# A change to a kernel

A Trainium2 kernel in raw Bass. Each change is traced through the code before it is run; then its result is given, and at the end why.

## The inputs

From the reference program:

~~~python
D_MODEL = 1024
BATCH = 1
SEQ = 1024
DEPTH = 2
DEC_BATCH = 8
DEC_SEQ = 1
PAST_LEN = 1024
PAGE_SIZE = 128
MIX_W = D_MODEL
POOL_W = MIX_W // 2
POOL_WINDOWS = (2, 4, 8, 16)
POOL_GROUPS = len(POOL_WINDOWS)
POOL_GC = POOL_W // POOL_GROUPS
POOL_HIST = max(POOL_WINDOWS) - 1
ATTN_W = MIX_W - POOL_W
HEAD_DIM = 64
VDIM = 2 * HEAD_DIM
N_HEADS = ATTN_W // VDIM
IN_W = POOL_W + 3 * ATTN_W
D_FF = 2816
CONV_W = 3
ROPE_THETA = 10000.0
Q_BLOCK = 128
EPS = 1e-6
kernel_name = "hymba_pool_diffattn_convffn_step"
F32 = jnp.float32
_drawn_inputs = setup_inputs
def setup_inputs(seed: int = 0) -> dict:
    key = jax.random.key(seed)
    ks = jax.random.split(key, 24)
    n = lambda i, shape: jax.random.normal(ks[i], shape, F32)
    n_pages = PAST_LEN // PAGE_SIZE
    n_used = DEC_BATCH * n_pages
    n_pool = n_used + max(1, n_used // 4)
    page_table = jax.random.permutation(ks[0], n_pool)[:n_used].reshape(DEC_BATCH, n_pages).astype(jnp.int32)
    return {
        "x_prompt": n(1, (BATCH, SEQ, D_MODEL)),
        "x_sample": n(2, (DEC_BATCH, DEC_SEQ, D_MODEL)),
        "cache_k": n(3, (DEPTH, n_pool, PAGE_SIZE, N_HEADS, VDIM)),
        "cache_v": n(4, (DEPTH, n_pool, PAGE_SIZE, N_HEADS, VDIM)),
        "state_pool": n(5, (DEPTH, DEC_BATCH, POOL_HIST, POOL_W)),
        "state_conv": n(6, (DEPTH, DEC_BATCH, CONV_W - 1, D_FF)),
        "page_table": page_table,
        "norm1_g": 1.0 + 0.02 * n(7, (DEPTH, D_MODEL)),
        "w_in": n(8, (DEPTH, D_MODEL, IN_W)) * D_MODEL ** -0.5,
        "pool_w": n(9, (DEPTH, POOL_GROUPS, POOL_GC, POOL_GC)) * POOL_GC ** -0.5,
        "pool_scale": 1.0 + 0.1 * n(10, (DEPTH, POOL_W)),
        "lam_q1": 0.1 * n(11, (DEPTH, HEAD_DIM)),
        "lam_k1": 0.1 * n(12, (DEPTH, HEAD_DIM)),
        "lam_q2": 0.1 * n(13, (DEPTH, HEAD_DIM)),
        "lam_k2": 0.1 * n(14, (DEPTH, HEAD_DIM)),
        "subln_g": 1.0 + 0.02 * n(15, (DEPTH, VDIM)),
        "w_out": n(16, (DEPTH, MIX_W, D_MODEL)) * MIX_W ** -0.5,
        "norm2_g": 1.0 + 0.02 * n(17, (DEPTH, D_MODEL)),
        "w_up": n(18, (DEPTH, D_MODEL, 2 * D_FF)) * D_MODEL ** -0.5,
        "conv_w": n(19, (DEPTH, CONV_W, D_FF)) * CONV_W ** -0.5,
        "conv_b": 0.01 * n(20, (DEPTH, D_FF)),
        "w_down": n(21, (DEPTH, D_FF, D_MODEL)) * D_FF ** -0.5,
        "final_g": 1.0 + 0.02 * n(22, (D_MODEL,)),
    }
def setup_inputs(seed=0):
    import zlib
    import numpy as np
    out = dict(_drawn_inputs(seed))
    spreads = {}
    factors = {'subln_g': 4.849, 'conv_b': 21.941, 'final_g': 8.065, 'norm2_g': 2.806}
    for name, (base, spread) in spreads.items():
        noise = np.random.default_rng([zlib.crc32(name.encode()), seed]).standard_normal(out[name].shape)
        drawn = base * np.exp(spread * noise) if base else spread * noise
        out[name] = __import__('jax').numpy.asarray(drawn.astype(out[name].dtype))
    for name, factor in factors.items():
        out[name] = (out[name] * factor).astype(out[name].dtype)
    return out
~~~

## The kernel

This version passes the check below. Parts that the changes do not touch are left out, as marked.

~~~python
import math
from contextlib import ExitStack
import numpy as np
import concourse.bass as bass
from concourse import mybir
F32 = mybir.dt.float32
F32R = mybir.dt.float32r
I32 = mybir.dt.int32
ALU = mybir.AluOpType
ACT = mybir.ActivationFunctionType
AX_X = mybir.AxisListType.X
P = 128
D_MODEL, SEQ, DEPTH, DEC_BATCH = 1024, 1024, 2, 8
PAST_LEN, PAGE_SIZE = 1024, 128
N_PAGES = PAST_LEN // PAGE_SIZE
RUN = 8
# ... lines 17 to 19 left out
N_HEADS, HEAD_DIM = 4, 64
# ... lines 21 to 25 left out
T = SEQ + DEC_BATCH
NT = 3
TW = T // NT
KC = D_MODEL // P
FC = D_FF // P
QT_N = SEQ // P
CONV_TAPS = 3
SLOTS = 3
U_HEAD = 6
# ... lines 35 to 46 stand in the diff
    g += [("s", 0, 0), ("s", 0, 1)]
# ... lines 48 to 54 stand in the diff
            t.append(("o", s - 1))
        if s == SOFTMAX_STEP:
            g.append(("soft",))
    t += [("o", QT_N - 1), ("o", QT_N)]
    g += [("wh", m) for m in range(KC)]
    return {k: n for n, k in enumerate(g)}, {k: n for n, k in enumerate(t)}
HG, HT = head_uses()
G_HEAD, T_HEAD, O_HEAD = len(HG), len(HT), QT_N + 1
# ... lines 63 to 69 left out
G_LAYER = G0_FFN + G_FFN * (FC - 1) + G_FFN - 1
assert G_LAYER % 2 == 0
T0_HEADS = 1
T0_NORM2 = T0_HEADS + T_HEAD * N_HEADS
# ... lines 74 to 79 stand in the diff
                      ("one_minus", DEPTH), ("cos", T), ("sin", T)):
    _at = sum(w for _, w in CON.values())
    CON[_name] = (_at, _width)
CON_W = sum(w for _, w in CON.values())
# ... lines 84 to 87 left out
PAR_W = sum(n for _, n in PAR.values())
def constants():
    c = np.zeros((P, CON_W), np.float32)
    def put(name, value, rows=slice(None)):
# ... lines 92 to 118 left out
def hybrid_decoder_kernel(nc, x_prompt, x_sample, cache_k, cache_v, state_pool, state_conv, page_table, norm1_g, w_in,
# ... lines 120 to 123 left out
    with ExitStack() as ctx:
        def sb(name, shape, dt=F32):
            return ctx.enter_context(nc.sbuf_tensor(name, shape, dt))
        def sem(name):
            return ctx.enter_context(nc.semaphore(name))
# ... lines 129 to 132 left out
        w_hi = sb("w_hi", [P, SLOTS, 1024], F32R)
        w_lo = sb("w_lo", [P, SLOTS, 1024], F32R)
# ... lines 135 to 137 left out
        rot = sb("rot", [P, 1168])
        bq = sb("bq", [P, T])
        qT = sb("qT", [P, T])
        kT = sb("kT", [P, T])
        v_tok = sb("v_tok", [P, QT_N, P])
        k_tok = v_tok
        mix_hi = sb("mix_hi", [P, T], F32R)
        mix_lo = sb("mix_lo", [P, T], F32R)
        a_T = sb("a_T", [P, 2, 512])
        k_page = sb("k_page", [P, 2, N_PAGES, P])
        v_page = sb("v_page", [P, 2, N_PAGES, P])
        stat = sb("stat", [P, 2, 8])
        small = sb("small", [P, 48])
# ... lines 151 to 154 left out
        v_dup = sb("v_dup", [16, P])
        lam = sb("lam", [P, 16])
        pages = sb("pages", [P, DEC_BATCH], I32)
        idx_k = sb("idx_k", [P, DEC_BATCH], I32)
        idx_v = sb("idx_v", [P, DEC_BATCH], I32)
        idx_now = sb("idx_now", [P, 1], I32)
        idx_inc = sb("idx_inc", [P, DEC_BATCH], I32)
        bank = ctx.enter_context(nc.psum_tensor("bank", [P, 8, 512], F32))
        t_bank = bank[:, 6, :]
        o_bank = bank[:, 7, :]
        p_bank = bank[:, 2, :]
        s_bank = bank[:, 5, :]
        table_in, params_in, lam_in_s, pages_in = sem("table_in"), sem("params_in"), sem("lam_landed"), sem("pages_in")
# ... lines 168 to 174 stand in the diff
        g_full, g_free = [sem("group0_full"), sem("group1_full")], [sem("group0_free"), sem("group1_free")]
        t_full, t_free = sem("tbank_full"), sem("tbank_free")
        p_full, p_free = sem("pbank_full"), sem("pbank_free")
        o_full, o_free = sem("obank_full"), sem("obank_free")
        w_hi_done, w_lo_done = sem("w_hi_done"), sem("w_lo_done")
        sq_done, acc_done, y_done, hi_done = sem("sq_done"), sem("acc_done"), sem("y_done"), sem("act_hi_done")
        lo_pool, lo_dve = sem("act_lo_pool"), sem("act_lo_dve")
        pool_d, roped, diag_done = sem("pool_d_done"), sem("roped"), sem("diag_done")
        y_hi_done, k_mul, k_red = sem("pool_y_hi_done"), sem("k_multiplied"), sem("k_reduced")
        att_bias, att_a, att_sq, mix_hi_done = sem("att_bias"), sem("att_weights"), sem("att_squares"), sem("mix_hi_done")
        idx_ready, idx_step = sem("idx_ready"), sem("idx_step")
        att_rms, pool_step, norm_diag, norm_rs = sem("att_rms"), sem("pool_step"), sem("norm_diag"), sem("norm_rs")
        soft_bias, soft_sel, v_used = sem("soft_bias"), sem("soft_sel"), sem("v_used")
        taps0, conv_done, silu_done, g_hi_done, g_lo_done = (sem("tap2_done"), sem("conv_done"), sem("silu_done"),
                                                             sem("gate_hi_done"), sem("gate_lo_done"))
        dve_step, act_step, lam_sum, lam_exp = sem("dve_step"), sem("act_step"), sem("lam_sum"), sem("lam_exp")
        def c_(name, rows=slice(None)):
            a, w = CON[name]
            return con[rows, a:a + w]
        def sl(n, width):
            return slice(n, n + width) if isinstance(n, int) else bass.ds(n, width)
        def c_at(name, n, width=1, rows=slice(None)):
            a, _ = CON[name]
            return con[rows, sl(n + a, width)]
        def p_at(name, layer, n, width=1):
# ... lines 200 to 205 stand in the diff
            return bank[:, 3 * p:3 * p + 3, 0:TW]
        def tiles(ap):
            return ap.rearrange("p (a b) -> p a b", a=NT)
        sq_ring = [scratch[:, i * T:(i + 1) * T] for i in range(3)]
        ue, pool_a, pool_b = scratch[:, 0:1167], scratch[:, 1167:2334], rot[:, 0:1167]
        pool_dd = scratch[:, 1167:1167 + T]
        v_T = rot[:, 0:T]
        ext, conv_c = scratch[:, 0:1050], scratch[:, 1050:2098]
        ext_tail = ext[:, 1024:1050]
        gate = rot[:, 0:T]
        spread = rot[:, 0:512].rearrange("p (j b a) -> p j b a", j=N_PAGES, b=8)
        o_norm = rot[:, 512:768].rearrange("p (s d) -> p s d", s=2)
        junk = rot[:, 768:896]
        s_score = rot[:, T + 8:T + 136].rearrange("p (c b j) -> p c b j", c=2, b=8)
        u_out, us_out, ks_out, conv_out = (rows_out[0:POOL_HIST, :], rows_out[32:40, :], rows_out[64:72, :],
                                           rows_out[96:122, :])
        lam_in = a_T[:, 0, :].rearrange("p (n d) -> p n d", n=4)
        soft = bq[0:16, 0:1025]
# ... lines 224 to 227 left out
        sel8, diag8 = small[0:16, 24:32], small[0:16, 32:40]
# ... lines 229 to 240 left out
        def full(eng, u):
            eng.wait_ge(g_full[u[0]], u[1] + 1)
        def released(eng, u):
            eng.wait_ge(g_free[u[0]], u[1] + 2)
# ... lines 245 to 328 left out
        def _(pool):
            for l in range(DEPTH):
                pool.dma_start(pool_new_sample[l, :, 0:POOL_HIST - 1, :], state_pool[l, :, 1:POOL_HIST, :]
                               ).then_inc(pool_copy, 16)
            def split_lo(n, slot):
                pool.wait_ge(w_hi_done, n + 1)
                pool.tensor_tensor(w_lo[:, slot, :], w_raw[:, slot, :], w_hi[:, slot, :].bitcast(F32), ALU.subtract
                                   ).then_inc(w_lo_done, 1)
            pool.memset(junk[:, :], 0.0).then_inc(w_lo_done, W_CREDIT)
            pool.wait_ge(w_lo_done, W_CREDIT)
            neghalf = c_("neghalf")
            IDX_STEPS = 2 * DEC_BATCH + 2
            pool.wait_ge(idx_ready, 1)
            def norm_lo(ni, t_use):
# ... lines 343 to 347 left out
            def norm_rms(ni, t_use):
                pool.wait_ge(t_free, t_use + 2)
# ... lines 350 to 356 stand in the diff
                pool.wait_ge(pool_step, it * O_HEAD + s + 1)
                pool.tensor_tensor(ss, ss, neghalf[0:rows], ALU.pow).then_inc(att_rms, 1)
            with pool.Fori(0, DEPTH) as l:
                n0 = l * U_LAYER
                split_lo(n0, 0)
                split_lo(n0 + 1, 1)
                norm_lo(l * 2, l * T_LAYER)
                with pool.Fori(0, N_HEADS) as h:
                    it = l * N_HEADS + h
                    n = l * U_LAYER + h * U_HEAD
                    def k_product(b):
                        pool.wait_ge(k_in[b % 2], (it * 4 + b // 2 + 1) * 16)
# ... lines 369 to 372 left out
                    def index_step(out, in0, in1):
                        nonlocal steps
# ... lines 375 to 390 stand in the diff
                    v_load(1)
                    split_lo(n + 2, 2)
                    split_lo(n + 3, 0)
                    split_lo(n + 4, 1)
                    released(pool, use_head(l, h, ("qb", 1)))
# ... lines 396 to 399 left out
                    for b in range(2, DEC_BATCH):
                        if b + 1 < DEC_BATCH:
                            k_load(b + 1)
                        k_product(b)
                    index_step(idx_k[:, :], idx_k[:, :], idx_inc[:, :])
# ... lines 405 to 415 stand in the diff
                f0 = l * U_LAYER + U_FFN0
                split_lo(f0 + 2, 2)
# ... lines 418 to 427 left out
        def _(act):
# ... lines 429 to 450 left out
            with act.Fori(0, DEPTH) as l:
# ... lines 452 to 454 left out
                with act.Fori(0, N_HEADS) as h:
# ... lines 456 to 479 left out
                    act.activation(u_out[:, :], t_bank[0:POOL_HIST, 0:P], ACT.Copy).then_inc(act_step, 1)
                    act.activation(us_out[:, :], t_bank[0:8, P:2 * P], ACT.Copy).then_inc(t_free, 1)
                    act.wait_ge(t_free, ta("uout") + 2)
                    act.dma_start(pool_new_prompt[l, 0, :, bass.ds(h * P, P)], u_out[:, :]).then_inc(u_out_s, 16)
# ... lines 484 to 486 left out
                    raw(("k",), kT)
                    for n in range(2):
                        full(act, ug(("qb", n)))
# ... lines 490 to 495 stand in the diff
                                   ).then_inc(act_step, 1)
                    act.activation(tiles(v_T), grp3(ug(("v",))[0]), ACT.Copy).then_inc(g_free[ug(("v",))[0]], 1)
                    act.wait_ge(v_out_s, it * 16)
                    for r in range(2):
                        act.wait_ge(t_full, ta(("k", r)) + 1)
                        act.activation(k_tok[:, 4 * r:4 * r + 4, :], t_bank.rearrange("p (a b) -> p a b", a=4), ACT.Copy
                                       ).then_inc(t_free, 1)
                    act.wait_ge(t_free, ta(("k", 1)) + 2)
                    act.dma_start(k_new_prompt[l, 0, :, :, h, :].rearrange("t p d -> p t d"), k_tok[:, :, :]
                                  ).then_inc(k_out_s, 16)
                    act.wait_ge(t_full, ta("small") + 1)
                    act.wait_ge(small_out, it * 32)
                    act.activation(ks_out[:, :], t_bank[0:8, 0:P], ACT.Copy).then_inc(act_step, 1)
                    act.activation(v_dup[:, :], t_bank[0:16, P:2 * P], ACT.Copy).then_inc(t_free, 1)
# ... lines 510 to 518 stand in the diff
                        act.wait_ge(t_full, ta(("v", r)) + 1)
                        act.activation(v_tok[:, 4 * r:4 * r + 4, :], t_bank.rearrange("p (a b) -> p a b", a=4), ACT.Copy
                                       ).then_inc(t_free, 1)
                    act.wait_ge(t_free, ta(("v", 1)) + 2)
# ... lines 523 to 525 left out
                    def exps(s):
                        width = (ORDER[s] + 1) * P
                        for c in range(2):
                            act.wait_ge(att_bias, it * 2 * QT_N + 2 * s + c + 1)
                            p = ug(("s", s, c))[0]
                            src = bank[:, 3 * p:3 * p + 2, :].rearrange("p a b -> p (a b)")[:, 0:width]
                            act.activation(probs[s % 2][:, c, 0:width], src, ACT.Exp,
# ... lines 533 to 545 stand in the diff
                    exps(0)
                    for s in range(QT_N):
# ... lines 548 to 551 left out
                        for r, blocks in enumerate(rounds(ORDER[s])):
# ... lines 553 to 556 left out
                            else:
                                act.wait_ge(t_full, ta(("p", s)) + 1)
                                act.activation(a_T[:, 1, 0:P * len(blocks)], t_bank[:, 0:P * len(blocks)], ACT.Copy
                                               ).then_inc(t_free, 1)
                        if s + 1 < QT_N:
                            exps(s + 1)
                        if s == SOFTMAX_STEP:
                            act.wait_ge(soft_bias, it + 1)
                            p = ug(("soft",))[0]
                            act.activation(soft[:, 0:PAST_LEN],
                                           bank[0:16, 3 * p:3 * p + 2, :].rearrange("p a b -> p (a b)"), ACT.Exp,
                                           bias=soft_nb, scale=HEAD_DIM ** -0.5, accum_out=soft_l
# ... lines 569 to 578 stand in the diff
                    full(act, u)
                    act.wait_ge(t_full, t_ffn(l, c, 0) + 1)
                    act.wait_ge(conv_done, l * FC + c)
                    rows = ext[:, 1026:1050].rearrange("p (b j) -> p b j", b=8)
                    act.activation(rows[:, :, 0:2], t_bank[:, 0:16].rearrange("p (b j) -> p b j", b=8), ACT.Copy
                                   ).then_inc(t_free, 1)
# ... lines 585 to 587 left out
                    act.activation(ext[:, 2 + 2 * TW:2 + SEQ], g[:, 2, 0:TW - 8], ACT.Copy).then_inc(act_step, 1)
                    act.activation(rows[:, :, 2], g[:, 2, TW - 8:TW], ACT.Copy).then_inc(g_free[u[0]], 1)
                    released(act, u)
                    act.activation(conv_c[:, :], ext[:, 2:1050], ACT.Identity, bias=p_at("conv_b", l, c),
                                   scale=p_at("conv_w", l, c + 2 * FC)).then_inc(taps0, 1)
# ... lines 593 to 655 left out
        def _(pe):
            def wait_free(u):
                pe.wait_ge(g_free[u[0]], u[1] + 1)
            def wait_t(seq):
                pe.wait_ge(t_free, seq + 1)
            def unit_ready(n):
                pe.wait_ge(w_lo_done, n + (1 + W_CREDIT))
            def up_unit(n, slot, u, norm_index=None):
                unit_ready(n)
                wait_free(u)
                g = grp(u[0])
                for k in range(KC):
                    if norm_index is not None:
                        pe.wait_ge((lo_pool, lo_dve)[k % 2], norm_index * (KC // 2) + k // 2 + 1)
                    for n_, (w, x) in enumerate(((w_hi, act_hi), (w_hi, act_lo), (w_lo, act_hi))):
                        for t in range(NT):
                            ins = pe.matmul(g[:, t, 0:TW], w[:, slot, k * P:(k + 1) * P],
# ... lines 673 to 689 stand in the diff
                wait_free(u)
                pe.wait_ge(x_in[t % 3], 16 * (t // 3 + 1))
                rows = P if t < QT_N else 8
                g = bank[:, 3 * u[0]:3 * u[0] + 2, :].rearrange("p a b -> p (a b)")
                for k in range(KC):
                    at = 1024 * (t % 3) + k * P
                    ins = pe.transpose(g[:, k * P:k * P + rows], scratch[0:rows, at:at + P], ident[0:rows, 0:rows])
                ins.then_inc(g_full[u[0]], 1)
# ... lines 698 to 700 left out
            for l in range(DEPTH):
                ins = pe.transpose(bank[:, 3 * u[0], l * P:l * P + PAR_W], k_tok[0:PAR_W, l, :],
# ... lines 703 to 718 left out
            with pe.Fori(0, DEPTH) as l:
                norm_sum(l * 2, use_layer(l, 0), l * T_LAYER)
                with pe.Fori(0, N_HEADS) as h:
                    it = l * N_HEADS + h
                    n0 = l * U_LAYER + h * U_HEAD
                    ug = lambda name: use_head(l, h, name)
                    ta = lambda name: t_head(l, h, name)
# ... lines 726 to 731 left out
                    wait_t(ta("uout"))
                    pe.transpose(t_bank[0:POOL_HIST, 0:P], ue[:, SEQ:SEQ + POOL_HIST], ident)
                    pe.transpose(t_bank[0:8, P:2 * P], u_hist[:, :, POOL_HIST], ident).then_inc(t_full, 1)
                    up_unit(n0 + 2, 2, ug(("k",)))
                    pe.wait_ge(diag_done, it + 1)
                    for n in range(2):
                        u = ug(("qb", n))
# ... lines 739 to 757 stand in the diff
                    pe.wait_ge(pw_in, (it + 1) * 16)
                    for t in range(NT):
# ... lines 760 to 773 stand in the diff
                        for c in range(2):
                            u = ug(("s", s, c))
                            wait_free(u)
                            rows = slice(c * HEAD_DIM, (c + 1) * HEAD_DIM)
                            for n, at in enumerate(range(0, i * P, 512)):
                                w = min(512, i * P - at)
                                pe.matmul(bank[:, 3 * u[0] + n, 0:w], qT[rows, i * P:(i + 1) * P],
                                          kT[rows, at:at + w], start=True, stop=True)
                            last = bank[:, 3 * u[0] + i // 4, (i % 4) * P:(i % 4 + 1) * P]
                            pe.matmul(last, qT[rows, i * P:(i + 1) * P], kT[rows, i * P:(i + 1) * P],
# ... lines 784 to 789 stand in the diff
                        pe.wait_ge(att_a, it * QT_N + s + 1)
                        for r, blocks in enumerate(rr):
                            to = (p_bank, t_bank)[r]
                            if r == 0:
                                pe.wait_ge(p_free, it * QT_N + s)
                            else:
                                wait_t(ta(("p", s)))
                            for n, b in enumerate(blocks):
# ... lines 798 to 803 stand in the diff
                                pe.wait_ge(p_free, it * QT_N + s + 1)
                            else:
                                pe.wait_ge(t_free, ta(("p", s)) + 2)
                            for n, b in enumerate(blocks):
                                ins = pe.matmul(o_bank[:, 0:P], a_T[:, r, n * P:(n + 1) * P],
# ... lines 809 to 834 stand in the diff
                                ins = pe.matmul(t_bank[:, j * 8:j * 8 + 8], soft[:, j * P:(j + 1) * P], sel8,
                                                start=True, stop=True)
                            ins.then_inc(t_full, 1)
# ... lines 838 to 845 stand in the diff
                            pe.wait_ge(k_red, (it + 1) * DEC_BATCH + K_CREDIT)
                            for j in range(N_PAGES):
                                pe.transpose(bank[0:16, 3 * u[0] + j // 4, (j % 4) * P:(j % 4 + 1) * P],
# ... lines 849 to 861 stand in the diff
                    pe.wait_ge(sc_in, (l * FC + c + 1) * 16)
                    wait_t(t_ffn(l, c, 0))
                    pe.matmul(t_bank[:, 0:16], state_in[0:16, :], ident[0:16, 0:16], start=True, stop=True
                              ).then_inc(t_full, 1)
                def new_rows(c):
                    pe.wait_ge(taps0, l * FC + c + 1)
                    wait_t(t_ffn(l, c, 1))
                    pe.transpose(t_bank[0:26, 0:P], ext_tail, ident).then_inc(t_full, 1)
# ... lines 870 to 894 left out
        def _(dve):
# ... lines 896 to 995 left out
            def add_rows(uses, ms=range(KC)):
                for m in ms:
                    u = uses(m)
                    full(dve, u)
                    dve.tensor_tensor(tiles(resid[:, m, :]), grp3(u[0]), tiles(resid[:, m, :]), ALU.add
                                      ).then_inc(g_free[u[0]], 1)
            with dve.Fori(0, DEPTH) as l:
                norm(l * 2, use_layer(l, 0), l * T_LAYER, lambda k: p_at("norm1_g", l, k))
                with dve.Fori(0, N_HEADS) as h:
# ... lines 1005 to 1049 left out
                    def k_sum(b):
                        dve.wait_ge(k_mul, it * DEC_BATCH + b + 1)
# ... lines 1052 to 1067 stand in the diff
                            u = ug(("s", s, c))
                            full(dve, u)
                            src = bank[:, 3 * u[0]:3 * u[0] + 2, :].rearrange("p a b -> p (a b)")[:, 0:width]
                            step(dve.tensor_reduce(stat[:, s % 2, c:c + 1], src, AX_X, ALU.max))
                            dve.tensor_scalar(stat[:, s % 2, 2 + c:3 + c], stat[:, s % 2, c:c + 1],
                                              -(HEAD_DIM ** -0.5), None, ALU.mult).then_inc(att_bias, 1)
                    def combine(s):
# ... lines 1075 to 1080 left out
                        step(dve.tensor_scalar(pr[:, 1, 0:width], pr[:, 1, 0:width], stat[:, s % 2, 5:6],
                                               lam[:, bass.ds(l, 1)], ALU.mult, ALU.mult))
                        dve.scalar_tensor_tensor(out=pr[:, 0, 0:width], in0=pr[:, 0, 0:width],
# ... lines 1084 to 1097 stand in the diff
                                                 op0=ALU.mult, op1=ALU.subtract).then_inc(t_free, 1)
                    maxima(0)
                    for s in range(QT_N):
                        if s >= 2:
# ... lines 1102 to 1108 stand in the diff
                            dve.tensor_tensor(spread[:, :, :, :], w, d, ALU.mult).then_inc(t_free, 1)
# ... lines 1110 to 1115 stand in the diff
                            src = bank[0:16, 3 * u[0]:3 * u[0] + 2, :].rearrange("p a b -> p (a b)")
                            step(dve.tensor_reduce(soft_m, src, AX_X, ALU.max))
# ... lines 1118 to 1120 left out
                            released(dve, u)
                            own = soft[:, PAST_LEN:PAST_LEN + 1]
                            step(dve.tensor_tensor(soft_l, soft_l, own, ALU.add))
                            step(dve.reciprocal(soft_l, soft_l))
# ... lines 1125 to 1134 stand in the diff
                norm(l * 2 + 1, use_layer(l, G0_NORM2), l * T_LAYER + T0_NORM2,
                     lambda k: p_at("norm2_g", l, k))
# ... lines 1137 to 1204 left out
~~~

## The check

Each version is built for the chip and then run in the instruction-level simulator with its race detector on. The run must end, and the outputs must be finite and agree with the reference within bounds. A version can fail by a data race, a semaphore race, a deadlock, NaN or inf, wrong values, a read of memory that it has not written, or a refusal by the build. The simulator fills memory that was never written with NaN and refuses most reads of bytes that still belong to an earlier tile. The race detector takes semaphore waits and drains, with what follows from them, as order. Queue order serves between TensorE's matmuls and transposes, except in the row-tile case below; on another engine it does not order a compute instruction's write after an earlier compute instruction's read, whatever the distance. It also counts as data races, when nothing orders them, two engines on one PSUM bank and 32-partition quadrant, reads included; two matmuls from different row tiles of one tiling mode into one bank and quadrant; and two Pool instructions in which different Q7 cores both read or both write the same 16 partitions, the cores being counted from each operand's start partition. A wait on an engine's compute instruction covers its earlier compute instructions. Most reads of SBUF or PSUM bytes last written under another tensor's name are refused, padding included.

## Change 1, to the kernel above

~~~diff
--- before.py
+++ after.py
@@ -35,12 +35,13 @@
 U_FFN0 = U_HEAD * N_HEADS
 U_LAYER = U_FFN0 + 3 * FC
 ORDER = [7, 0, 6, 1, 5, 2, 4, 3]
-SOFTMAX_STEP = 0
-VALUES_STEP = 2
+SOFTMAX_STEP = 1
+WEIGHTS_STEP = 3
+VALUES_AT = {4: (0, 1), 5: (2, 3), 6: (4, 5), 7: (6, 7)}
 def rounds(i):
     return [list(range(a, min(a + 4, i + 1))) for a in range(0, i + 1, 4)]
 def head_uses():
-    g, t = [("u",), ("q",), ("k",), ("qb", 0), ("qb", 1), ("v",), ("y",)], ["state", "uout"]
+    g, t = [("u",), ("q",), ("k",), ("qb", 0), ("qb", 1), ("y",), ("v",)], ["state", "uout"]
     t += [("k", 0), ("k", 1), "small"]
     g += [("wg", m) for m in range(KC)]
     t += [("v", 0), ("v", 1)]
@@ -48,7 +49,7 @@
     for s in range(QT_N):
         if s + 1 < QT_N:
             g += [("s", s + 1, 0), ("s", s + 1, 1)]
-        if s == VALUES_STEP:
+        if s == WEIGHTS_STEP:
             t.append("soft")
         t += [("p", s)] * (len(rounds(ORDER[s])) - 1)
         if s >= 1:
@@ -74,6 +75,9 @@
 T0_FFN = T0_NORM2 + 1
 T_LAYER = T0_FFN + 2 * FC
 W_CREDIT, K_CREDIT, V_CREDIT = SLOTS, 2, 2
+SAMPLES = QT_N - 1
+def out_rows(n):
+    return (SEQ, DEC_BATCH) if n == SAMPLES else (ORDER[min(n, QT_N - 1)] * P, P)
 CON = {}
 for _name, _width in (("ident", P), ("ones", P), ("causal", P), ("delta", 64), ("rowsel", 8), ("sign", 2),
                       ("compsel", 2), ("group", 1), ("neghalf", 1), ("eps", 1), ("poolstep", 16), ("poolinv", 4), ("poolhead", 64), ("lam_init", DEPTH),
@@ -168,7 +172,7 @@
         x_in = [sem(f"x_in{i}") for i in range(3)]
         w_in_s = [sem(f"w_landed{i}") for i in range(SLOTS)]
         k_in = [sem(f"k_landed{i}") for i in range(2)]
-        v_in = [sem(f"v_landed{i}") for i in range(2)]
+        v_in = [sem(f"v_landed{i}") for i in range(4)]
         pw_in, sp_in, sc_in = sem("pool_w_landed"), sem("state_pool_landed"), sem("state_conv_landed")
         k_out_s, v_out_s, small_out, u_out_s = sem("k_stored"), sem("v_stored"), sem("small_stored"), sem("u_stored")
         conv_out_s, pool_copy, y_out = sem("conv_stored"), sem("pool_copied"), [sem("y_stored0"), sem("y_stored1")]
@@ -200,6 +204,8 @@
             a, _ = PAR[name]
             return par[:, layer, sl(n + a, width)]
         ident, ones = c_("ident"), c_("ones")
+        def value_slot(b):
+            return (v_page, k_page)[b % 4 // 2][:, b % 2, :, :]
         def grp(p):
             return bank[:, 3 * p:3 * p + 3, :]
         def grp3(p):
@@ -350,7 +356,7 @@
                 pool.tensor_tensor(rs[:, :], rs[:, :], neghalf.broadcast_to([P, QT_N + 1]), ALU.pow
                                    ).then_inc(norm_rs, 1)
             def head_rms(l, it, s):
-                rows = P if s < QT_N else 8
+                rows = out_rows(s)[1]
                 ss = stat[0:rows, s % 2, 6:7]
                 pool.wait_ge(att_sq, it * O_HEAD + s + 1)
                 pool.tensor_tensor(ss, ss, c_("eps")[0:rows], ALU.add).then_inc(pool_step, 1)
@@ -375,16 +381,24 @@
                         pool.wait_ge(idx_step, it * IDX_STEPS + steps)
                         pool.tensor_tensor(out, in0, in1, ALU.add).then_inc(idx_step, 1)
                         steps += 1
-                    def load(b, cache, dst, rows, landed, used):
-                        pool.wait_ge(used, it * DEC_BATCH + b + 1)
-                        index_step(idx_now[:, :], rows[:, b:b + 1], idx_inc[:, 0:1])
-                        pool.indirect_dma_start(dst[:, b % 2, :, :].rearrange("p t d -> p (t d)"), None, cache,
-                                                bass.IndirectOffsetOnAxis(rows[:, b:b + 1], 0)
-                                                ).then_inc(landed[b % 2], 16)
+                    def load(cache, dst, rows, landed):
+                        index_step(idx_now[:, :], rows, idx_inc[:, 0:1])
+                        pool.indirect_dma_start(dst.rearrange("p t d -> p (t d)"), None, cache,
+                                                bass.IndirectOffsetOnAxis(rows, 0)).then_inc(landed, 16)
                     def k_load(b):
-                        load(b, cache_k, k_page, idx_k, k_in, k_red)
+                        if b < 2:
+                            pool.wait_ge(v_used, it * DEC_BATCH + b + 1)
+                        else:
+                            pool.wait_ge(k_red, it * DEC_BATCH + b + 1)
+                        load(cache_k, k_page[:, b % 2, :, :], idx_k[:, b:b + 1], k_in[b % 2])
                     def v_load(b):
-                        load(b, cache_v, v_page, idx_v, v_in, v_used)
+                        if b < 2:
+                            pool.wait_ge(v_used, it * DEC_BATCH)
+                        elif b < 4:
+                            pool.wait_ge(k_red, (it + 1) * DEC_BATCH + K_CREDIT)
+                        else:
+                            pool.wait_ge(v_used, it * DEC_BATCH + b - 4 + V_CREDIT + 1)
+                        load(cache_v, value_slot(b), idx_v[:, b:b + 1], v_in[b % 4])
                     k_load(0)
                     k_load(1)
                     v_load(0)
@@ -405,11 +419,11 @@
                     split_lo(n + 6, 0)
                     split_lo(n + 7, 1)
                     for s in range(QT_N + 1):
+                        for b in {1: (2, 3), 4: (4, 5), 5: (6, 7)}.get(s, ()):
+                            v_load(b)
                         head_rms(l, it, s)
-                        if VALUES_STEP <= s < VALUES_STEP + DEC_BATCH - 2:
-                            v_load(s - VALUES_STEP + 2)
-                    for s in range(2):
-                        pool.wait_ge(v_in[s], (it + 1) * 16 * (DEC_BATCH // 2))
+                    for s in range(4):
+                        pool.wait_ge(v_in[s], (it + 1) * 16 * (DEC_BATCH // 4))
                     index_step(idx_v[:, :], idx_v[:, :], idx_inc[:, :])
                     assert steps == IDX_STEPS
                 norm_lo(l * 2 + 1, l * T_LAYER + T0_NORM2)
@@ -490,6 +504,9 @@
                         act.activation(bq[:, n * 512:(n + 1) * 512], grp(ug(("qb", n))[0])[:, 0, :], ACT.Copy
                                        ).then_inc(g_free[ug(("qb", n))[0]], 1)
                     hi(5, ug(("k",)))
+                    full(act, ug(("y",)))
+                    act.activation(tiles(mix_hi[:, :]), grp3(ug(("y",))[0]), ACT.Copy,
+                                   scale=p_at("pool_scale", l, h)).then_inc(y_hi_done, 1)
                     full(act, ug(("v",)))
                     act.wait_ge(roped, it * 2 + 2)
                     act.activation(rot[:, T:T + 8], grp(ug(("v",))[0])[:, NT - 1, TW - 8:TW], ACT.Copy
@@ -510,9 +527,6 @@
                     act.wait_ge(t_free, ta("small") + 2)
                     act.dma_start(k_new_sample[l, :, 0, h, :], ks_out[:, :]).then_inc(small_out, 16)
                     act.dma_start(v_new_sample[l, :, 0, h, :], v_dup[0:8, :]).then_inc(small_out, 16)
-                    full(act, ug(("y",)))
-                    act.activation(tiles(mix_hi[:, :]), grp3(ug(("y",))[0]), ACT.Copy,
-                                   scale=p_at("pool_scale", l, h)).then_inc(y_hi_done, 1)
                     hi(6, ug(("v",)))
                     act.wait_ge(k_out_s, it * 16 + 16)
                     for r in range(2):
@@ -533,13 +547,13 @@
                                            bias=stat[:, s % 2, 2 + c:3 + c], scale=HEAD_DIM ** -0.5,
                                            accum_out=stat[:, s % 2, 4 + c:5 + c]).then_inc(g_free[p], 1)
                     def squares(s):
-                        rows = P if s < QT_N else 8
+                        rows = out_rows(s)[1]
                         act.wait_ge(o_full, it * O_HEAD + s + 1)
-                        src = o_bank if s < QT_N else s_bank
+                        src = s_bank if s == SAMPLES else o_bank
                         act.activation(junk[0:rows, :], src[0:rows, 0:P], ACT.Square,
                                        accum_out=stat[0:rows, s % 2, 6:7]).then_inc(att_sq, 1)
                     def mix(s):
-                        at, n = (ORDER[s] * P, P) if s < QT_N else (SEQ, 8)
+                        at, n = out_rows(s)
                         act.wait_ge(t_full, ta(("o", s)) + 1)
                         act.activation(mix_hi[:, at:at + n], t_bank[:, 0:n], ACT.Copy, scale=sub_gain
                                        ).then_inc(mix_hi_done, 1)
@@ -569,10 +583,10 @@
                                            ).then_inc(act_step, 1)
                             act.activation(soft[:, PAST_LEN:PAST_LEN + 1], bank[0:16, 3 * p + 2, 0:1], ACT.Exp,
                                            bias=soft_nb, scale=HEAD_DIM ** -0.5).then_inc(g_free[p], 1)
+                    squares(QT_N - 1)
                     mix(QT_N - 2)
-                    squares(QT_N - 1)
+                    squares(QT_N)
                     mix(QT_N - 1)
-                    squares(QT_N)
                     mix(QT_N)
                 norm(l * 2 + 1, use_layer(l, G0_NORM2 - 1), l * T_LAYER + T0_NORM2)
                 def evacuate_a(c, u):
@@ -673,17 +687,20 @@
                                             x[:, k, t * TW:(t + 1) * TW], start=(k == 0 and n_ == 0),
                                             stop=(k == KC - 1 and n_ == 2))
                 ins.then_inc(g_full[u[0]], 1)
+            def down_part(slot, m, u, tiles_=range(NT), first=True, last=True):
+                if first:
+                    wait_free(u)
+                g = grp(u[0])
+                for n_, (w, x) in enumerate(((w_hi, mix_hi), (w_hi, mix_lo), (w_lo, mix_hi))):
+                    for t in tiles_:
+                        ins = pe.matmul(g[:, t, 0:TW], w[:, slot, m * P:(m + 1) * P], x[:, t * TW:(t + 1) * TW],
+                                        start=(n_ == 0), stop=(n_ == 2))
+                if last:
+                    ins.then_inc(g_full[u[0]], 1)
             def down_unit(n, slot, uses):
                 unit_ready(n)
                 for m in range(KC):
-                    u = uses(m)
-                    wait_free(u)
-                    g = grp(u[0])
-                    for n_, (w, x) in enumerate(((w_hi, mix_hi), (w_hi, mix_lo), (w_lo, mix_hi))):
-                        for t in range(NT):
-                            ins = pe.matmul(g[:, t, 0:TW], w[:, slot, m * P:(m + 1) * P], x[:, t * TW:(t + 1) * TW],
-                                            start=(n_ == 0), stop=(n_ == 2))
-                    ins.then_inc(g_full[u[0]], 1)
+                    down_part(slot, m, uses(m))
             pe.wait_ge(table_in, 16)
             for t in range(QT_N + 1):
                 u = use(0, t)
@@ -739,19 +756,6 @@
                         wait_free(u)
                         pe.matmul(grp(u[0])[:, 0, :], ones, bq[:, n * 512:(n + 1) * 512], start=True, stop=True
                                   ).then_inc(g_full[u[0]], 1)
-                    up_unit(n0 + 3, 0, ug(("v",)))
-                    pe.wait_ge(roped, it * 2 + 2)
-                    for r in range(2):
-                        wait_t(ta(("k", r)))
-                        for a in range(4):
-                            i = 4 * r + a
-                            ins = pe.transpose(t_bank[:, a * P:(a + 1) * P], kT[:, i * P:(i + 1) * P], ident)
-                        ins.then_inc(t_full, 1)
-                    wait_t(ta("small"))
-                    released(pe, ug(("v",)))
-                    pe.transpose(t_bank[0:8, 0:P], kT[:, SEQ:T], ident)
-                    pe.transpose(t_bank[0:16, P:2 * P], rot[:, SEQ:T + 8], ident
-                                 ).then_inc(t_full, 1)
                     u = ug(("y",))
                     wait_free(u)
                     pe.wait_ge(pool_d, it + 1)
@@ -760,14 +764,30 @@
                         ins = pe.matmul(grp(u[0])[:, t, 0:TW], pw[:, :], pool_dd[:, t * TW:(t + 1) * TW],
                                         start=True, stop=True)
                     ins.then_inc(g_full[u[0]], 1)
-                    released(pe, u)
-                    down_unit(n0 + 4, 1, lambda m: ug(("wg", m)))
-                    for r in range(2):
-                        wait_t(ta(("v", r)))
+                    up_unit(n0 + 3, 0, ug(("v",)))
+                    def turn(name, r, src):
+                        wait_t(ta((name, r)))
                         for a in range(4):
                             i = 4 * r + a
-                            ins = pe.transpose(t_bank[:, a * P:(a + 1) * P], v_T[:, i * P:(i + 1) * P], ident)
+                            ins = pe.transpose(t_bank[:, a * P:(a + 1) * P], src[:, i * P:(i + 1) * P], ident)
                         ins.then_inc(t_full, 1)
+                    pe.wait_ge(roped, it * 2 + 2)
+                    turn("k", 0, kT)
+                    released(pe, ug(("y",)))
+                    unit_ready(n0 + 4)
+                    for m in range(KC):
+                        down_part(1, m, ug(("wg", m)))
+                        if m == 0:
+                            turn("k", 1, kT)
+                        if m == 1:
+                            wait_t(ta("small"))
+                            released(pe, ug(("v",)))
+                            pe.transpose(t_bank[0:8, 0:P], kT[:, SEQ:T], ident)
+                            pe.transpose(t_bank[0:16, P:2 * P], rot[:, SEQ:T + 8], ident).then_inc(t_full, 1)
+                        if m == KC - 3:
+                            turn("v", 0, v_T)
+                        if m == KC - 2:
+                            turn("v", 1, v_T)
                     def scores(s):
                         i = ORDER[s]
                         width = (i + 1) * P
@@ -784,6 +804,12 @@
                                       start=True, stop=False)
                             ins = pe.matmul(last, ident, c_("causal"), start=False, stop=True)
                             ins.then_inc(g_full[u[0]], 1)
+                    def values(b):
+                        pe.wait_ge(v_in[b % 4], (it * 2 + b // 4 + 1) * 16)
+                        for t in range(RUN):
+                            ins = pe.matmul(s_bank[0:8, 0:P], spread[:, t, b, :], value_slot(b)[:, t, :],
+                                            start=(b == 0 and t == 0), stop=False)
+                        ins.then_inc(v_used, 1)
                     def weigh(s):
                         i = ORDER[s]
                         rr = rounds(i)
@@ -798,6 +824,13 @@
                                 ins = pe.transpose(to[:, n * P:(n + 1) * P], probs[s % 2][:, 0, b * P:(b + 1) * P],
                                                    ident)
                             ins.then_inc((p_full, t_full)[r], 1)
+                        if s == min(VALUES_AT):
+                            pe.wait_ge(t_free, ta("soft") + 2)
+                        for b in VALUES_AT.get(s, ()):
+                            values(b)
+                        if s == max(VALUES_AT):
+                            pe.matmul(s_bank[0:8, 0:P], diag8, v_dup[:, :], start=False, stop=True
+                                      ).then_inc(o_full, 1)
                         pe.wait_ge(o_free, it * O_HEAD + s + 1)
                         for r, blocks in enumerate(rr):
                             if r == 0:
@@ -809,26 +842,17 @@
                                                 v_tok[:, b, :], start=(b == 0), stop=(b == i))
                         ins.then_inc(o_full, 1)
                     def turn_out(s):
-                        rows = P if s < QT_N else 8
+                        rows = out_rows(s)[1]
                         pe.wait_ge(o_free, it * O_HEAD + s + 2)
                         wait_t(ta(("o", s)))
                         pe.matmul(t_bank[:, 0:rows], o_norm[0:rows, s % 2, :], ident[0:rows, 0:rows], start=True,
                                   stop=True).then_inc(t_full, 1)
-                    def values(b):
-                        if b == 0:
-                            pe.wait_ge(t_free, ta("soft") + 2)
-                            pe.wait_ge(o_free, it * O_HEAD + 1)
-                        pe.wait_ge(v_in[b % 2], (it * 4 + b // 2 + 1) * 16)
-                        for t in range(RUN):
-                            ins = pe.matmul(s_bank[0:8, 0:P], spread[:, t, b, :], v_page[:, b % 2, t, :],
-                                            start=(b == 0 and t == 0), stop=False)
-                        ins.then_inc(v_used, 1)
                     pe.wait_ge(t_free, ta(("v", 1)) + 2)
                     scores(0)
                     for s in range(QT_N):
                         if s + 1 < QT_N:
                             scores(s + 1)
-                        if s == VALUES_STEP:
+                        if s == WEIGHTS_STEP:
                             pe.wait_ge(soft_sel, it + 1)
                             wait_t(ta("soft"))
                             for j in range(N_PAGES):
@@ -838,8 +862,6 @@
                         weigh(s)
                         if s >= 1:
                             turn_out(s - 1)
-                        if s >= VALUES_STEP:
-                            values(s - VALUES_STEP)
                         if s == SOFTMAX_STEP:
                             u = ug(("soft",))
                             wait_free(u)
@@ -849,13 +871,18 @@
                                              s_score[:, :, :, j], ident)
                             pe.matmul(bank[0:16, 3 * u[0] + 2, 0:1], comp8, ones[:, 0:1], start=True, stop=True
                                       ).then_inc(g_full[u[0]], 1)
-                    for b in range(QT_N - VALUES_STEP, DEC_BATCH):
-                        values(b)
-                    pe.matmul(s_bank[0:8, 0:P], diag8, v_dup[:, :], start=False, stop=True).then_inc(o_full, 1)
                     turn_out(QT_N - 1)
                     turn_out(QT_N)
+                    unit_ready(n0 + 5)
+                    pe.wait_ge(t_free, ta(("o", QT_N - 1)) + 2)
+                    assert ORDER[-1] * P >= TW and (ORDER[-1] + 1) * P <= 2 * TW
+                    for m in range(2):
+                        down_part(2, m, ug(("wh", m)), (0, 2), last=False)
                     pe.wait_ge(t_free, ta(("o", QT_N)) + 2)
-                    down_unit(n0 + 5, 2, lambda m: ug(("wh", m)))
+                    for m in range(2):
+                        down_part(2, m, ug(("wh", m)), (1,), first=False)
+                    for m in range(2, KC):
+                        down_part(2, m, ug(("wh", m)))
                 norm_sum(l * 2 + 1, use_layer(l, G0_NORM2), l * T_LAYER + T0_NORM2)
                 f0 = l * U_LAYER + U_FFN0
                 def state_rows(c):
@@ -1052,16 +1079,17 @@
                         src = k_page[:, b % 2, :, :].rearrange("p j (c d) -> p j c d", c=2)
                         dve.tensor_reduce(s_score[:, :, b, :].rearrange("p c j -> p j c"), src, AX_X, ALU.add
                                           ).then_inc(k_red, 1)
-                    for b in range(4):
-                        k_sum(b)
                     u = ug(("y",))
                     dve.wait_ge(y_hi_done, it + 2)
                     dve.scalar_tensor_tensor(out=tiles(mix_lo[:, :]), in0=grp3(u[0]), scalar=p_at("pool_scale", l, h),
                                              in1=tiles(mix_hi[:, :].bitcast(F32)), op0=ALU.mult, op1=ALU.subtract
                                              ).then_inc(g_free[u[0]], 1)
-                    for b in range(4, DEC_BATCH):
-                        add_rows(lambda m: ug(("wg", m)), range(2 * b - 8, 2 * b - 6))
+                    for b in range(4):
                         k_sum(b)
+                    for m in range(KC):
+                        add_rows(lambda m_: ug(("wg", m_)), (m,))
+                        if m in (1, 4):
+                            k_sum(4 + m // 3)
                     def maxima(s):
                         width = (ORDER[s] + 1) * P
                         for c in range(2):
@@ -1084,14 +1112,14 @@
                                                  scalar=stat[:, s % 2, 4:5], in1=pr[:, 1, 0:width], op0=ALU.mult,
                                                  op1=ALU.subtract).then_inc(att_a, 1)
                     def normalise(s):
-                        rows = P if s < QT_N else 8
+                        rows = out_rows(s)[1]
                         dve.wait_ge(att_rms, it * O_HEAD + s + 1)
                         ss = stat[0:rows, s % 2, 6:7]
-                        src = o_bank if s < QT_N else s_bank
+                        src = s_bank if s == SAMPLES else o_bank
                         dve.tensor_scalar(o_norm[0:rows, s % 2, :], src[0:rows, 0:P], ss, None, ALU.mult
                                           ).then_inc(o_free, 1)
                     def mix(s):
-                        at, n = (ORDER[s] * P, P) if s < QT_N else (SEQ, 8)
+                        at, n = out_rows(s)
                         dve.wait_ge(mix_hi_done, it * O_HEAD + s + 1)
                         dve.scalar_tensor_tensor(out=mix_lo[:, at:at + n], in0=t_bank[:, 0:n],
                                                  scalar=sub_gain, in1=mix_hi[:, at:at + n].bitcast(F32),
@@ -1102,7 +1130,7 @@
                             mix(s - 2)
                         if s >= 1:
                             normalise(s - 1)
-                        if s == VALUES_STEP:
+                        if s == WEIGHTS_STEP:
                             dve.wait_ge(t_full, ta("soft") + 1)
                             w = t_bank[:, 0:64].rearrange("p (j b a) -> p j b a", j=8, a=1).broadcast_to([P, 8, 8, 8])
                             d = c_("delta").rearrange("p (o b a) -> p o b a", o=1, b=8).broadcast_to([P, 8, 8, 8])
@@ -1110,6 +1138,9 @@
                         combine(s)
                         if s + 1 < QT_N:
                             maxima(s + 1)
+                        if s == 0:
+                            k_sum(6)
+                            k_sum(7)
                         if s == SOFTMAX_STEP:
                             u = ug(("soft",))
                             full(dve, u)
@@ -1125,10 +1156,10 @@
                             step(dve.tensor_tensor(soft_cf, soft_l, lam[0:16, bass.ds(l + 8, 1)], ALU.mult))
                             step(dve.tensor_scalar(sel8, c_("rowsel", slice(0, 16)), soft_cf, None, ALU.mult))
                             dve.tensor_scalar(diag8, sel8, own, None, ALU.mult).then_inc(soft_sel, 1)
+                    normalise(QT_N - 1)
                     mix(QT_N - 2)
-                    normalise(QT_N - 1)
+                    normalise(QT_N)
                     mix(QT_N - 1)
-                    normalise(QT_N)
                     mix(QT_N)
                     add_rows(lambda m: ug(("wh", m)))
                     assert step.n == STEP_HEAD, step.n
~~~

### Trace

1. The hunks, in order.
- Constants: `SOFTMAX_STEP` 0 to 1, `WEIGHTS_STEP = 3`, `VALUES_AT`; `y` and `v` swap in `g`; `"soft"` moves in `t`.
- `out_rows`: index 7 is the 8 sample rows, index 8 is `ORDER[7] = 3`.
- `v_in` grows to four semaphores; `value_slot(b)` gives `v_page` for b = 0, 1, 4, 5 and `k_page` for b = 2, 3, 6, 7.
- Pool: new waits in `k_load` and `v_load`; loads at s = 1, 4, 5; final `v_in` waits.
- ACT: the `y` copy moves up; `squares`, `mix` and the tail change.
- PE: `down_part`; `y` before `v`; transposes between the `wg` parts; `values` inside `weigh`; split `wh` parts.
- DVE: `k_sum` spread out; `normalise`, `mix` and the tail change.

2. Do the engines follow the new `g` and `t` order? `g`: u0, q1, k2, qb 3 and 4, y5, v6, wg 7 to 14, s(0) 15 and 16, s(1) 17 and 18, s(2) 19 and 20, soft 21, s(3) 22 and 23. The count stays 41. PE issues qb, y, v, wg, scores 0, 1, 2, soft, scores(3), as listed. `t`: k0, k1, small, v0, v1 match the `turn` calls; then p0, o0, p2, o1, soft, o2, p4, o3, with `soft` issued before `weigh(3)` and `turn_out(2)`. Both lists match.

3. Is `s_bank` free for the whole sample accumulation? `s_bank = bank[:, 5, :]` is the third bank of `grp(1)`. The `soft` use writes `bank[0:16, 3 * u[0] + 2, 0:1]`, now with index 21 in place of 19: the same parity, so the same group. `use_head` is left out. Even if the bank is 5, that write at s = 1 and its read by ACT come before `values(0)` at s = 4: `pe.wait_ge(t_free, ta("soft") + 2)` follows `soft_sel`, which follows `released(dve, u)`. Scores use banks `3 * u[0] + n` with n at most 1. The `wh` writes to bank 5 come after `turn_out(QT_N)`, which waits for `normalise(8)` and so for both readers of `s_bank`. The dropped `o_free` wait in `values` is covered by `weigh(0)`, which waits `o_free >= it * O_HEAD + 1` earlier on PE. Bank 5 has one owner at a time.

4. Does `o_full` count correctly with the samples at index 7? With it = 0, `weigh(0..6)` give 1 to 7. In `weigh(7)` the `diag8` matmul gives 8 and the `o_bank` matmuls give 9 after `o_free >= 8`, that is credit 1 plus `normalise(0..6)`. `squares(7)` waits for 8 and reads `s_bank`; `squares(8)` waits for 9 and reads `o_bank`. The `o_bank` write follows `normalise(6)`, its last reader. Both increments come from TensorE, whose matmuls complete in program order by the Trainium skill, "PSUM — Partial Sum Buffer". `squares(8)` overwrites `stat[:, 0, 6]` after `o_full >= 9`, hence after `normalise(6)`. `normalise(8)` writes `o_norm[:, 0]`, read by `turn_out(6)`; DVE's `mix(QT_N - 2)` waits `mix_hi_done >= 7`, which ACT gives after that `t_full`. `normalise(7)` follows `mix(5)` at s = 7 likewise. Counts and slots agree.

5. The `v_used` waits; value = 2 + number of finished `values`. `k_load(0)` waits `8it + 1`, that is 8it − 1 values: `values(6)` of the previous head, the last reader of `k_page` slot 0. `k_load(1)` waits `8it + 2`: `values(7)`. `v_load(0)` and `v_load(1)` wait `8it`: `values(5)`, covering both `v_page` slots. `v_load(4)` waits `8it + 3`: `values(0)`; `v_load(7)` waits `8it + 6`: `values(3)`, on `k_page` slot 1. At it = 0 the first waits are 1, 2, 0, met by the credit. Each reuse is ordered.

6. Values into `k_page`. `v_load(2)` and `v_load(3)` wait `k_red >= 8(it + 1) + 2`, all eight `k_sum`, each after its `k_mul`. `k_load(b >= 2)` waits `8it + b + 1`, that is `k_sum(b - 2)`. Landing: `v_in[b % 4]` gets two loads a head; `values(b)` waits `(2it + b // 4 + 1) * 16`, for it = 7, b = 7: 256, and the final Pool wait is 8 × 32 = 256. The second load on a semaphore is issued only after the reader of the first finished, so no wait can be met by mixed increments. The name is `k_page` on both the write and the read.

7. Can Pool's order deadlock? `k_sum` on DVE: 0 to 3, then 4 at m = 1, 5 at m = 4 (`4 + 4 // 3`), 6 and 7 after `maxima(1)`: eight in all. Pool's k loop needs `k_sum(5)` for `k_load(7)` and nothing later; of Pool's splits the `wg` parts need only `split_lo(n + 4, 1)`, issued before. `split_lo(n + 6)` and `(n + 7)` follow the loop and need ACT's `hi(5)` and `hi(6)`, both before the `v` copies. At s = 1 Pool waits for `k_sum(7)`, on DVE at s = 0, ahead of `normalise(0)`. At s = 4 `v_load(4)` needs `values(0)` in `weigh(4)`, after `turn_out(2)`, needing `head_rms(2)`: done. At s = 5 `v_load(6)` needs `values(2)` in `weigh(5)`, after `turn_out(3)` and `combine(5)`, which follows `normalise(4)`: `head_rms(4)` is done. `weigh(6)` needs loads 4 and 5, `weigh(7)` loads 6 and 7. No cycle appears.

8. The moved `y` work. PE's `up_unit` for `v` waits for the qb1 release, given by ACT before `hi(5)`. wg0 shares `y`'s group and waits for DVE's `mix_lo` release, now ahead of `k_sum(0)`. wg1 shares `v`'s group, released by ACT after `roped`. Does the earlier `mix_hi` write race the previous head's `wh` reads? `full(act, ug(("y",)))` waits on a later TensorE matmul, which covers them. `released(pe, ug(("y",)))` orders both `mix` halves before wg0. The DVE lines between `roped` and the `y` step are left out; PE's `y` matmul now precedes its `roped` wait, which adds no dependence on `v`.

9. Transposes between the `wg` parts. `turn("k", 1)` waits for ACT's k0 copy; `small` for k1; `turn("v", 0)` for ACT's `small` copy; `turn("v", 1)` for the v0 copy, after `hi(6, ug(("v",)))` and `k_out_s`. None waits on `wg`. `v_T` is read after `released(pe, ug(("v",)))` at m = 1. All are in bank 6, away from the open groups.

10. The split `wh` parts. TW = 1032 / 3 = 344; block 3 is columns 384 to 511: 384 ≥ 344 and 512 ≤ 688, so the assert holds. Tiles 0 and 2 (0–343, 688–1031) need indices 0 to 5 and 7, samples included; `t_free >= ta(("o", 7)) + 2` is DVE's `mix(7)`, covering earlier ones. `mix(8)` writes columns 384–511 only, disjoint from those reads. Tile 1 waits for `("o", 8)`. Each tile has its own bank with `start=(n_ == 0)`, and `g_full` rises once per use. `down_unit` and its `unit_ready` stay equivalent.

11. `spread` (`rot[:, 0:512]`) is written at s = 3 after the `v_T` transposes and read until `weigh(7)`; the next head's first `rot` writer is in lines left out, and all `values` now end earlier in PE's order than before. `index_step` count: 16 loads plus 2 = `IDX_STEPS`. Two more semaphores, no new buffer.

12. Weighing. No printed line shows a fault: counts, slots and orders all close. The riskiest new access is the value DMA into `k_page`, closed by `pool.wait_ge(k_red, (it + 1) * DEC_BATCH + K_CREDIT)` before it and by `pool.wait_ge(v_used, it * DEC_BATCH + b + 1)` before the next key load. The residual risk lies in left-out lines. The forecast is a pass.

Verdict before the run: it passes the check (chance of passing: 77 in 100).

### Result

The version failed with a data race.

~~~text
RaceCondition: Single-core race (core 0)
WRITE(rot) without proper synchronization with prior op WRITE(rot) which is Activation instruction #96, but this WRITE is only synchronized with Activation instructions through #95.
Prior Instruction I-1251 : ACT Activation wait:S[obank_full]>=R[Activation_tmp_1248] out=[dt.float32@rot_set+768:[[1168, 8], [1, 128]], dt.float32@stat_set+14:[[16, 8], [1, 1]]] in=[dt.float32@bank_set+2560:[[4096, 8], [1, 128]], 0, 1, 0] func=ActivationFunctionType.Square  update:S[att_squares]++1
Current Instruction I-1259 : ACT Activation wait:S[obank_full]>=R[Activation_tmp_1256] out=[dt.float32@rot_set+768:[[1168, 128], [1, 128]], dt.float32@stat_set+6:[[16, 128], [1, 1]]] in=[dt.float32@bank_set+3584:[[4096, 128], [1, 128]], 0, 1, 0] func=ActivationFunctionType.Square  update:S[att_squares]++1
~~~

## Trying a fix

Both message instructions are ACT squares writing `junk`, `rot[:, 768:896]`. The prior, I-1251, reads bank offset 2560 = 5 × 512, `s_bank`, on 8 partitions: `squares(QT_N - 1)`. The current, I-1259, reads 3584 = 7 × 512, `o_bank`: `squares(QT_N)`. Before the change ACT's `mix(QT_N - 1)` stood between them; its `t_full` wait followed `turn_out(7)`, `normalise(7)`, `head_rms` and so square 7. The reordered tail puts `squares(QT_N)` first. Its `o_full` count 9 follows only `normalise(6)`, and `mix(QT_N - 2)` likewise covers only square 6. A repair can make each square wait for the previous one. Waiting on `att_sq` inside `squares` keeps the new tail order. Square 7 already follows square 6 through `att_a` and `combine(7)`; the shared wait covers every pair.

~~~diff
--- before.py
+++ after.py
@@ -551,4 +551,5 @@
                         act.wait_ge(o_full, it * O_HEAD + s + 1)
                         src = s_bank if s == SAMPLES else o_bank
+                        act.wait_ge(att_sq, it * O_HEAD + s)
                         act.activation(junk[0:rows, :], src[0:rows, 0:P], ACT.Square,
                                        accum_out=stat[0:rows, s % 2, 6:7]).then_inc(att_sq, 1)
~~~

Before `squares(s)` of head `it`, exactly `it * O_HEAD + s` squares have been issued, and `head_rms` confirms that `att_sq` carries no credit. The wait therefore needs only earlier ACT work, cannot deadlock, and orders both writes of `junk`. The next increment comes after the wait, so the semaphore does not race. The `stat` and `o_norm` slots are ordered already. The remaining risk is a second race that this one hid, likely in the value loads or the split `wh` parts. Chance of passing: 82 in 100.

The patched version passed the check.

The run confirms that the added wait closes the reported race and that no further fault shows; the patched version was not run on a chip. It orders the two writes of `junk` and keeps the new tail order. Square 8 can no longer start before square 7 completes, an overlap given up; for the squares already ordered, as 7 after 6, the wait is redundant. "follows only `normalise(6)`" is too narrow: count 9 also follows `combine(7)`.

## Why change 1 failed

For the race detector, two ACT writes to the same bytes need a semaphore chain or a drain between them; queue order does not count. Before the change `mix(QT_N - 1)` carried that chain, through `o_free >= 9` at it = 0, into the next square. Likely only the checker objects (not run on a chip): no printed line reads `junk`, and the sums go to different `stat` bytes.

The trace in hindsight. Step 4 went wrong. It checked one output of `squares`: "`squares(8)` overwrites `stat[:, 0, 6]` after `o_full >= 9`, hence after `normalise(6)`", and closed with "Counts and slots agree." That suffices for `stat`, which alternates by `s % 2`. The same activation also writes `junk[0:rows, :]`, which has no slot index, so its previous writer is `squares(7)`. The step's chain stopped one short, and no step names `junk`. Step 12's "No printed line shows a fault: counts, slots and orders all close" is therefore false.

Step 2's "The count stays 41" is a miscount: 7 + 8 + 16 + 1 + 8 = 40. It has no bearing on the race. Step 7 pairs `split_lo(n + 6)` and `(n + 7)` with `hi(5)` and `hi(6)`, which by the printed slots is one unit low: `split_lo(n + 6, 0)` goes with `hi(6, ug(("v",)))`, the `v` unit having held slot 0. The `hi` call for unit `n + 7` is not printed, so its place before the `v` copies was not shown. This too has no bearing on the race. The trace named no second fault.

To carry over. When a reorder moves instructions on an engine other than TensorE, list every output of each moved instruction, the discarded main output of an `accum_out` activation included. For each output, follow the waits or drains back to the last writer of the same bytes and to any reader since. A buffer without a slot index has its own previous write as that writer, unless another view of the same bytes (here `v_T` and `junk` both lie in `rot`) was written in between.
